# A change to a kernel

A Trainium2 kernel in Tile. Each change is traced through the code before it is run; then its result is given, and at the end why.

## The inputs

From the reference program:

~~~python
D_MODEL = 1024
BATCH = 1
SEQ = 256
DEPTH = 2
CHUNK = 64
MEM_LEN = 256
HEAD_GROUP = 64
A_WIDTH = 384
B_WIDTH = 320
C_WIDTH = 320
MIX_WIDTH = A_WIDTH + B_WIDTH + C_WIDTH
N_MIX_GROUPS = MIX_WIDTH // HEAD_GROUP
C_GROUPS = C_WIDTH // HEAD_GROUP
A_KERNEL = 31
B_KERNEL = 3
GMLP_BLOCK = 128
PROJ_WIDTH = 2 * A_WIDTH + 3 * B_WIDTH + 2 * C_WIDTH
X_HEADS = 4
X_HEAD_DIM = D_MODEL // X_HEADS
D_FF = 2816
N_EXPERTS = 8
TOP_K = 2
D_EXPERT = 3584
N_DENSE = (DEPTH + 1) // 2
N_MOE = DEPTH // 2
EPS = 1e-6
HEAD_DIM = 64
N_HEADS_A = 8
N_HEADS_B = 8
N_KV_HEADS_B = 2
DILATED_BRANCHES = ((128, 1), (512, 4), (2048, 16))
WINDOW_B = 128
REL_BUCKETS = 32
REL_MAX_DIST = 1024
N_REL_HEADS = N_HEADS_A + N_HEADS_B
D_ATTN_IN = (3 * N_HEADS_A + N_HEADS_B + 2 * N_KV_HEADS_B) * HEAD_DIM
D_ATTN_OUT = (N_HEADS_A + N_HEADS_B) * HEAD_DIM
RWKV_HEAD = 64
RWKV_HEADS = D_MODEL // RWKV_HEAD
DECAY_LORA = 64
AAA_LORA = 64
GATE_LORA = 128
D_FF_2 = 4 * D_MODEL
NORM_EPS = 1e-6
def setup_inputs(seed=0):
    out = dict(first_inputs(seed))
    for name, value in second_inputs(seed + 1).items():
        if name != "x":
            out[name + "_2"] = value
    return out
def setup_inputs(seed=0):
    import zlib
    import numpy as np
    out = dict(_drawn_inputs(seed))
    spreads = {}
    factors = {'ln_c_g': 3.19,
     'ln_c_b': 2.718,
     'norm_x_g': 7.948,
     'norm_mem_g': 3.091,
     'attn_sink_2': 8.0,
     'rk_gn_b_2': 5.81,
     'rk_w1_2': 2.864,
     'rk_w2_2': 3.247}
    for name, (base, spread) in spreads.items():
        noise = np.random.default_rng([zlib.crc32(name.encode()), seed]).standard_normal(out[name].shape)
        drawn = base * np.exp(spread * noise) if base else spread * noise
        out[name] = __import__('jax').numpy.asarray(drawn.astype(out[name].dtype))
    for name, factor in factors.items():
        out[name] = (out[name] * factor).astype(out[name].dtype)
    return out
~~~

## The kernel

This version passes the check below. Parts that the changes do not touch are left out, as marked.

~~~python
import math
from contextlib import ExitStack, contextmanager
import numpy as np
import concourse.bass as bass
import concourse.tile as tile
from concourse import mybir
F32 = mybir.dt.float32
F32R = mybir.dt.float32r
I32 = mybir.dt.int32
U32 = mybir.dt.uint32
BF16 = mybir.dt.bfloat16
AF = mybir.ActivationFunctionType
OP = mybir.AluOpType
AX = mybir.AxisListType
PSUM = bass.MemoryType.PSUM
P = 128
D = 1024
KD = 8
S = 256
FF = 2816
E = 8
FE = 3584
NEG = -1e30
# ... lines 24 to 65 left out
class Pack:
    def __init__(self):
        self.at, self.parts, self.n = {}, [], 0
    def add(self, name, a):
        a = np.asarray(a, np.float32).reshape(P, -1)
        self.at[name] = (self.n, self.n + a.shape[1])
        self.parts.append(a)
        self.n += a.shape[1]
    def array(self):
        return np.ascontiguousarray(np.concatenate(self.parts, 1))
def constants():
    c = Pack()
    i = np.arange(P)
    c.add("ident", np.eye(P))
    c.add("ones", np.ones((P, P)))
    c.add("before", (i[:, None] < i[None, :]).astype(np.float32))
    c.add("iota", np.broadcast_to(i[None, :], (P, P)))
    g = np.arange(16)
# ... lines 84 to 89 stand in the diff
    n = ((np.abs(d) <= 64) & ok).astype(int) + ((d % 4 == 0) & ok) + ((d % 16 == 0) & ok)
    bias = np.concatenate([np.tile(np.where(n > 0, np.log(np.maximum(n, 1)), NEG), (8, 1)),
                           np.tile(np.where(np.abs(d) <= 128, 0.0, NEG), (8, 1))])
    j = np.arange(64)
    for d in range(2):
        same = i[:, None] // 64 == i[None, :] // 64
        first = (i[:, None] < i[None, :]) if d == 0 else (i[:, None] > i[None, :])
        c0 = math.exp(-0.5)
# ... lines 98 to 103 stand in the diff
def prepare(inp):
    a = {}
    a["x"] = inp["x"].reshape(S, D)
    a["mem"] = inp["mem"].reshape(S, D)
# ... lines 108 to 110 left out
    for L in range(2):
# ... lines 112 to 115 left out
        a[f"xk{L}"] = tiles_by_columns(inp["w_xkv"][L][:, :D])
        a[f"xv{L}"] = np.ascontiguousarray(inp["w_xkv"][L][:, D:])
# ... lines 118 to 142 left out
    a["rk_l1"] = tiles_by_columns(np.concatenate(
        [cat2(inp[f"rk_{n}1_2"][0]) for n in "wag"], 1))
# ... lines 145 to 166 left out
    a["final_g"] = inp["norm_final_g"].reshape(1, D)
    return a, c.at, f.at
ROWS = {"ffn_g": (0, 1024), "ln_c_g": (1024, 1344), "ln_c_b": (1344, 1664), "gmlp_b": (1664, 2304)}
class K:
    def __init__(self, tc, d, cat, fat, ctx):
# ... lines 172 to 174 left out
        pool = lambda name, bufs=1, **kw: ctx.enter_context(tc.tile_pool(name=name, bufs=bufs, **kw))
        self.const = pool("const")
        self.hp = pool("hp")
        self.sm = pool("sm", 3)
        self.dram = pool("dram", 1, space=bass.MemoryType.DRAM)
        self.ps = pool("ps", 1, space=PSUM)
        self.feats = self.const.tile([P, d["feats"].shape[1]], F32, name="feats")
        self.cons = self.const.tile([P, d["consts"].shape[1]], F32, name="cons")
# ... lines 183 to 190 stand in the diff
            yield
    def load_consts(self):
        self.nc.sync.dma_start(self.cons, self.d["consts"])
        self.nc.sync.dma_start(self.feats, self.d["feats"])
    def c(self, name):
        i, j = self.cat[name]
        return self.cons[:, i:j]
    def f(self, name):
        i, j = self.fat[name]
        return self.feats[:, i:j]
    def bank(self, tag="mm", bufs=2, dt=F32):
        return self.ps.tile([P, 512], dt, name="ps_" + tag, tag=tag, bufs=bufs)
    def rsqrt(self, x, n, scale, eps, op=OP.add):
        nc = self.nc
        v, y, q, m = (self.sm.tile([P, n], F32, name="rs_" + a) for a in "vyqm")
        nc.vector.tensor_scalar(v, x, scale, eps, op0=OP.mult, op1=op)
        nc.vector.tensor_scalar(y.bitcast(I32), v.bitcast(I32), -0.5, float(0x5F3759DF),
                                op0=OP.mult, op1=OP.add)
        nc.vector.tensor_scalar(m, v, -0.5, None, op0=OP.mult)
        for _ in range(3):
            if n <= 2:
                for i in range(n):
                    c = slice(i, i + 1)
                    nc.vector.tensor_scalar(q[:, c], y[:, c], y[:, c], m[:, c], op0=OP.mult, op1=OP.mult)
                for i in range(n):
                    c = slice(i, i + 1)
                    nc.vector.tensor_scalar(y[:, c], q[:, c], 1.5, y[:, c], op0=OP.add, op1=OP.mult)
            else:
                nc.vector.tensor_mul(q, y, y)
                nc.vector.tensor_mul(q, q, m)
                nc.vector.scalar_tensor_tensor(y, q, 1.5, y, op0=OP.add, op1=OP.mult)
        return y
    def row_tile(self, name, ap, n, pool=None, tag=None):
        t = (pool or self.row).tile([P, n], F32, name=name, tag=tag or "row")
        self.nc.sync.dma_start(t, bass.AP(tensor=ap.tensor, offset=ap.offset, ap=[[0, P], [1, n]]))
# ... lines 226 to 229 left out
    def weights(self, ap, shape, gain=None):
        nc = self.nc
        m = math.prod(shape[1:])
        st = self.wst.tile([P, 2048], F32, name="wst")
# ... lines 234 to 239 left out
        per = 1024 // m
# ... lines 241 to 264 left out
    def rows(self, name, k0, n, gain=None):
# ... lines 266 to 271 left out
    def product(self, out, terms, start=True, stop=True):
        n = len(terms) * 3
        i = 0
        for lh, ll, rh, rl in terms:
            for a, b in ((lh, rh), (ll, rh), (lh, rl)):
                self.nc.tensor.matmul(out, a, b, start=start and i == 0, stop=stop and i == n - 1,
                                      skip_group_check=True)
# ... lines 279 to 299 left out
        for k0 in range(0, KD, 2):
# ... lines 301 to 311 left out
        for k0, b in self.turned(h, r):
# ... lines 313 to 318 left out
    def proj_T(self, w, xT, t0, n, evac):
        hi, lo = xT
        for i in range(t0, t0 + n, 2):
            c = min(2, t0 + n - i)
            ws = self.cols(w, i, c)
            b = self.bank().rearrange("p (c s) -> p c s", c=2)
            for j in range(c):
                wh, wl = ws[j]
                self.product(b[:, j], [(wh[:, k], wl[:, k], hi[:, k], lo[:, k])
                                       for k in range(wh.shape[1])])
            evac(i, b[:, :c])
    def accs(self):
        return [[self.bank("acc", 4) for _ in range(2)] for _ in range(2)]
    def down(self, acc, xh, xl, w, k0, n, first, last, gain=None):
# ... lines 333 to 341 left out
    def proj(self, w, xT, gain=None):
        hi, lo = xT
        acc = self.accs()
        for k in range(0, KD, 2):
            self.down(acc, lambda j: hi[:, k + j], lambda j: lo[:, k + j], w, k, 2, k == 0, k == KD - 2,
                      None if gain is None else [gain[:, k + j:k + j + 1] for j in range(2)])
        return acc
# ... lines 349 to 353 left out
    def by_group(self, r):
# ... lines 355 to 358 left out
        rT = self.sm.tile([16, S], F32, name="rT", bufs=2)
        nc.scalar.copy(rT, pt[0:16, :S])
        gT = self.c("groups_T").rearrange("p (k c) -> p k c", k=8)
        for k0 in range(0, 8, 2):
# ... lines 363 to 367 left out
    def mixer(self, h, L, filler):
        nc = self.nc
        ctx = ExitStack()
        with ctx:
            mp = ctx.enter_context(self.tc.tile_pool(name=f"mix{L}", bufs=1, reuse_waits="tile"))
# ... lines 373 to 444 left out
            mu = self.sm.tile([P, 2], F32, name="mu")
# ... lines 446 to 520 left out
        kT = pool.tile([P, KD, S], F32, name="kT", tag="kT", bufs=1)
        v = pool.tile([P, 2, D], F32, name="v", tag="v", bufs=1)
        self.proj_T(f"xk{L}", xT, 0, 8, lambda i, b: nc.scalar.copy(kT[:, i:i + 2], b))
        acc = self.proj(f"xv{L}", xT)
# ... lines 525 to 528 left out
    def cross(self, h, kv, L):
        nc = self.nc
        kT, v = kv
        with ExitStack() as ctx:
            mp = ctx.enter_context(self.tc.tile_pool(name=f"cross{L}", bufs=1, reuse_waits="tile"))
# ... lines 534 to 565 left out
        sm = self.sm.tile([P, n], F32, name="smm")
        nc.vector.reduce_max(mx, s, axis=AX.X)
# ... lines 568 to 574 left out
    def ffn(self, h):
        nc = self.nc
        with ExitStack() as ctx:
            mp = ctx.enter_context(self.tc.tile_pool(name="ffn", bufs=2, reuse_waits="tile"))
# ... lines 579 to 591 left out
    def moe(self, h):
        nc = self.nc
        with ExitStack() as ctx:
            mp = ctx.enter_context(self.tc.tile_pool(name="moe", bufs=1, reuse_waits="tile"))
            xn = mp.tile([P, 2, D], F32, name="xn", tag="oh")
# ... lines 597 to 624 left out
            ev = mp.tile([P, 2], F32, name="ev")
# ... lines 626 to 633 left out
            at = mp.tile([P, 2, E], F32, name="at")
            cb = mp.tile([P, 2, E], F32, name="cb")
# ... lines 636 to 718 left out
    def moe_block(self, mp, e, i, x, acc):
# ... lines 720 to 733 left out
        bt = self.bank("tr")
# ... lines 735 to 739 left out
        for k0 in (0, 2):
# ... lines 741 to 749 left out
    def add_normed(self, up, h, acc, g, tag="u"):
# ... lines 751 to 765 left out
    def bias_table(self, pool):
# ... lines 767 to 770 left out
        row = pool.tile([16, 511], F32, name="relrow", tag="as", bufs=3)
        one = pool.tile([32, 511], F32, name="relone", tag="apT", bufs=2)
# ... lines 773 to 776 left out
        scr = self.dram.tile([16, 511], F32, name="relscr")
        nc.sync.dma_start(scr, row)
        m = pool.tile([P, 16, 384], F32, name="biasm")
        nc.sync.dma_start(m, bass.AP(tensor=scr.tensor, offset=scr.offset, ap=[[1, P], [511, 16], [1, 384]]))
        return m
    def attention(self, h):
        nc = self.nc
        with ExitStack() as ctx:
            mp = ctx.enter_context(self.tc.tile_pool(name="att", bufs=1, reuse_waits="tile"))
# ... lines 786 to 790 left out
            kT = mp.tile([P, 5, S], F32, name="akT")
# ... lines 792 to 814 left out
            oT = (self.xp.tile([P, KD, S], F32R, name="ao_h", tag="xT_h"),
                  self.xp.tile([P, KD, S], F32R, name="ao_l", tag="xT_l"))
            for q in range(8):
                if q % 2 == 0:
                    bo = self.bank("acc", 4).rearrange("p (c s) -> p c s", c=2)
                for half in range(2):
# ... lines 821 to 832 left out
                    sm = self.sm.tile([P, 2], F32, name="asm")
# ... lines 834 to 849 left out
                    bt = self.bank("tr")
# ... lines 851 to 863 left out
    def mlp(self, h, L):
        nc = self.nc
        with ExitStack() as ctx:
            mp = ctx.enter_context(self.tc.tile_pool(name=f"mlp{L}", bufs=2, reuse_waits="tile"))
            xT = self.norm_T(h, self.f(f"norm2_{L}2"))
            acc = self.accs()
            for i in range(0, 32, 2):
# ... lines 871 to 874 left out
                self.proj_T(f"mlp1{L}", xT, i, 2, lambda _, b: nc.scalar.activation(r, b, AF.Relu))
                nc.gpsimd.tensor_mul(q, r, r)
                self.split(ah, al, q)
                self.down(acc, lambda j: ah[:, j], lambda j: al[:, j], f"mlp2{L}", i, 2, i == 0, i == 30)
            self.add_normed(mp, h, acc, self.norm2(L, 3))
# ... lines 880 to 899 stand in the diff
                    b = self.bank("tr")
                    for f in range(2):
                        for c in range(4):
                            cs = slice(f * S + c * 64, f * S + c * 64 + 64)
                            for par in range(2):
                                src = slice(64 - 64 * par, 128 - 64 * par)
                                nc.tensor.matmul(b[64 * par:64 * par + 64, cs], y[src, f0 + f, c],
                                                 self.ident[src, src], start=True, stop=True,
# ... lines 908 to 916 stand in the diff
            gn = self.f("norm2_10")
# ... lines 918 to 962 stand in the diff
                    for cc in range(2):
                        src = slice(cc * 64, cc * 64 + 64)
# ... lines 965 to 1003 stand in the diff
        nc.sync.dma_start(a2, self.d["rk_a2"])
        sg = mp.tile([P, 2, D], F32, name="rsg")
        for t in range(2):
            for hf in range(2):
                cl = slice(hf * 512, (hf + 1) * 512)
# ... lines 1009 to 1017 stand in the diff
            nc.tensor.matmul(b[:, :S], a2[d * 64:d * 64 + 64, f * P:(f + 1) * P], aT[d * 64:d * 64 + 64],
# ... lines 1019 to 1029 stand in the diff
                nc.tensor.matmul(b[:, t * S:(t + 1) * S], sg[:, t, f * P:(f + 1) * P], dec,
                                 start=True, stop=True, skip_group_check=True)
            b4 = b.rearrange("p (t x s) -> p t x s", t=2, x=2)
            e1, e2, e3 = (mp.tile([P, S], F32, name=n, bufs=2) for n in ("e1", "e2", "e3"))
            nc.scalar.activation(e1.rearrange("p (t s) -> p t s", t=2), b4[:, :, 0], AF.Exp)
            nc.scalar.activation(e2.rearrange("p (t s) -> p t s", t=2), b4[:, :, 1], AF.Exp)
            nc.scalar.activation(e3.rearrange("p (t s) -> p t s", t=2), b4[:, :, 1], AF.Exp, scale=-1.0)
# ... lines 1037 to 1083 stand in the diff
        x = lp.tile([P, 32, 32], F32, name="lx")
        tmp = lp.tile([P, 1024], F32, name="lt")
# ... lines 1086 to 1091 stand in the diff
            nc.vector.transpose(n[ps].rearrange("p t s -> p (t s)"),
                                nt[ps, :, t0:t0 + 32].rearrange("p q t -> p t q"))
        for s in (range(31) if d == 0 else range(31, 0, -1)):
            ts = slice(s + 1, 32) if d == 0 else slice(0, s)
            js = slice(0, s + 1) if d == 0 else slice(s, 32)
            nt_, nj = ts.stop - ts.start, js.stop - js.start
            tv = tmp[:, :nt_ * nj].rearrange("p (t j) -> p t j", t=nt_)
# ... lines 1099 to 1217 stand in the diff
        nc = tc.nc
        k.load_consts()
        h = k.hp.tile([P, 2, D], F32, name="h")
        nc.sync.dma_start(h, d["x"].rearrange("(t p) c -> p t c", p=P))
        want = lambda *n: stage is None or stage == "all" or stage in n
        with k.dense("a"):
            if want("mix0", "x0", "f0", "mix1", "x1", "moe", "b1", "l0"):
                block1(k, h, want)
            if want("b1", "all"):
                g = k.row_tile("final", d["final_g"], D)
# ... lines 1228 to 1238 left out
def block1(k, h, want):
    tc, nc, d = k.tc, k.nc, k.d
    with ExitStack() as ctx:
        if want("x0", "x1", "b1", "l0"):
            kp = ctx.enter_context(tc.tile_pool(name="kv", bufs=1, reuse_waits="tile"))
# ... lines 1244 to 1279 left out
~~~

## The check

Each version is built for the chip and then run in the instruction-level simulator with its race detector on. The run must end, and the outputs must be finite and agree with the reference within bounds. A version can fail by a data race, a semaphore race, a deadlock, NaN or inf, wrong values, a read of memory that it has not written, or a refusal by the build. The simulator fills memory that was never written with NaN and refuses most reads of bytes that still belong to an earlier tile. Tile gives a tile its slot at its first write; tiles of one tag take their slots in the order in which the code first writes them, while other ready work may be reordered; a deadlock over slots is found when the kernel is built. The race detector takes semaphore waits and drains, with what follows from them, as order. Queue order serves between TensorE's matmuls and transposes, except in the row-tile case below; on another engine it does not order a compute instruction's write after an earlier compute instruction's read, whatever the distance. It also counts as data races, when nothing orders them, two engines on one PSUM bank and 32-partition quadrant, reads included; two matmuls from different row tiles of one tiling mode into one bank and quadrant; and two Pool instructions in which different Q7 cores both read or both write the same 16 partitions, the cores being counted from each operand's start partition. A wait on an engine's compute instruction covers its earlier compute instructions. Most reads of SBUF or PSUM bytes last written under another tensor's name are refused, padding included.

## Change 1, to the kernel above

~~~diff
--- before.py
+++ after.py
@@ -84,6 +84,10 @@
     ind = np.stack([(g[None, :] == 2 * k + i[:, None] // 64) for k in range(8)], 1)
     c.add("groups", ind.astype(np.float32))
     c.add("groups_T", pad_tile(ind.transpose(2, 1, 0).reshape(16, -1).T.astype(np.float32), P).T)
+    ev = np.zeros((P, 16))
+    for par in range(2):
+        ev[np.arange(8) * 2 + par, par * 8 + np.arange(8)] = 1
+    c.add("even", ev)
     d = np.arange(512) - 255
     buckets = (bucket(d)[None, :] == np.arange(32)[:, None]).astype(np.float32)
     ok = np.abs(d) <= 255
@@ -98,6 +102,7 @@
         c.add(f"decay{d}", np.stack([same & ~first, same & ~first & (i[:, None] != i[None, :])], 1) * c0)
         f = (i[:, None] % 64 < j[None, :]) if d == 0 else (i[:, None] % 64 > j[None, :])
         c.add(f"strict{d}", f.astype(np.float32))
+        c.add(f"nstrict{d}", -f.astype(np.float32))
         c.add(f"upto{d}", (f | (i[:, None] % 64 == j[None, :])).astype(np.float32))
     return c, np.concatenate([buckets, bias.astype(np.float32)])[:, 510::-1]
 HEAD_COLS = np.arange(D).reshape(8, 2, 64).transpose(1, 0, 2).reshape(-1)
@@ -183,8 +188,8 @@
         self.ident = self.c("ident")
         self.uid = 0
     @contextmanager
-    def dense(self, name, st=4, wb=5):
-        pool = self.tc.tile_pool
+    def dense(self, name, st=4, wb=5, side=None):
+        pool = lambda **kw: self.tc.tile_pool(side=side, **kw)
         with pool(name="wst" + name, bufs=st, reuse_waits="tile") as self.wst, pool(name="whp" + name, bufs=wb, reuse_waits="tile") as self.whp, \
                 pool(name="wlp" + name, bufs=wb, reuse_waits="tile") as self.wlp, pool(name="xp" + name, bufs=2, reuse_waits="tile") as self.xp, \
                 pool(name="row" + name, bufs=2, reuse_waits="tile") as self.row, pool(name="wk" + name, bufs=1, reuse_waits="tile") as self.wk:
@@ -880,20 +885,38 @@
     def rwkv(self, h):
         nc, tc = self.nc, self.tc
         with ExitStack() as ctx:
-            rp = ctx.enter_context(tc.tile_pool(name="rw", bufs=1, reuse_waits="tile"))
-            rT, kT, kk = (rp.tile([P, KD, S], F32, name=n) for n in ("rT", "rkT", "kk"))
-            vx = rp.tile([P, KD, 4, 64], F32, name="vx")
-            tT = rp.tile([65, 2, S], F32, name="tT")
-            aT = rp.tile([P, S], F32, name="aT")
-            gT = rp.tile([P, 2, S], F32, name="gT")
-            nc.gpsimd.memset(tT[64:65], 1.0)
-            with self.dense("c", 3, 4):
-                self.rwkv_inputs(h, rT, kT, kk, vx, tT, aT, gT)
-            yp = ctx.enter_context(tc.tile_pool(name="ry", bufs=1, reuse_waits="tile"))
-            y = yp.tile([P, KD, 4, 64], F32, name="ry")
-            for d in range(2):
-                self.rwkv_dir(d, rT, kT, kk, vx, tT, aT, gT, y)
-            with self.dense("d"):
+            pool = lambda ctx, name, side, bufs=1: ctx.enter_context(
+                tc.tile_pool(name=name, bufs=bufs, side=side, reuse_waits="tile"))
+            lp = pool(ctx, "rwl", "left")
+            vx = lp.tile([P, KD, 4, 64], F32, name="vx")
+            gT = lp.tile([P, 2, S], F32, name="gT")
+            y = lp.tile([P, KD, 4, 64], F32, name="ry")
+            scr = self.dram.tile([2, 4, P, KD, 448], F32, name="rwscr")
+            with ExitStack() as left:
+                with ExitStack() as right:
+                    rz = pool(right, "rwz", "right")
+                    rT, z0, z1, rk = (rz.tile([P, KD, S], F32, name=n) for n in ("rT", "z0", "z1", "rk"))
+                    tT = rz.tile([65, 2, S], F32, name="tT")
+                    aT = rz.tile([P, S], F32, name="aT")
+                    nc.gpsimd.memset(tT[64:65], 1.0)
+                    with self.dense("c", 3, 4, "right"):
+                        self.rwkv_inputs(h, rT, z0, z1, rk, vx, tT, aT, gT)
+                    cp = pool(left, "rwc", "left")
+                    nt, xt, pc, bon = ([cp.tile(sh, F32, name=f"{n}{d}") for d in range(2)] for n, sh in (
+                        ("nt", [P, KD * 4, 64]), ("xt", [P, KD * 4, 64]), ("pc", [P, KD, 4]), ("bon", [P, KD, 4])))
+                    ip = pool(left, "rwi", "left")
+                    bp = pool(right, "rwb", "right")
+                    for d in range(2):
+                        self.rwkv_blocks(bp, d, rT, z0, z1, rk, tT, aT, nt[d], pc[d], bon[d], scr)
+                        self.rwkv_inverse(ip, d, nt[d], xt[d])
+                with ExitStack() as right:
+                    kp = pool(right, "rwk", "right")
+                    gw = [self.rwkv_gates(kp, d, vx, gT, bon[d], y) for d in range(2)]
+                    st = [None, None]
+                    for i in range(4):
+                        for d in range(2):
+                            st[d] = self.rwkv_chunk(kp, d, i, st[d], scr, xt[d], pc[d], vx, gw[d], y)
+            with self.dense("d", side="right"):
                 yT = (self.xp.tile([P, KD, S], F32R, name="ry_h", tag="xT_h"),
                       self.xp.tile([P, KD, S], F32R, name="ry_l", tag="xT_l"))
                 for f0 in range(0, KD, 2):
@@ -908,9 +931,10 @@
                                                  skip_group_check=True)
                     self.split(yT[0][:, f0:f0 + 2], yT[1][:, f0:f0 + 2], b.rearrange("p (f s) -> p f s", f=2))
                 self.add_normed(self.wk, h, self.proj("rk_o", yT), self.norm2(1, 1))
-    def rwkv_inputs(self, h, rT, kT, kk, vx, tT, aT, gT):
-        nc = self.nc
-        with self.tc.tile_pool(name="rin", bufs=1, reuse_waits="tile") as mp:
+    def rwkv_inputs(self, h, rT, z0, z1, rk, vx, tT, aT, gT):
+        nc = self.nc
+        lo_, hi_ = slice(0, 64), slice(64, 128)
+        with self.tc.tile_pool(name="rin", bufs=1, side="right", reuse_waits="tile") as mp:
             hT = mp.tile([P, KD, S + 2], F32, name="hT")
             nc.gpsimd.memset(hT[:, :, 0:1], 0.0)
             nc.gpsimd.memset(hT[:, :, S + 1:S + 2], 0.0)
@@ -918,45 +942,64 @@
             for k0, b in self.turned(h, self.rms(h)):
                 for k in range(k0, k0 + 2):
                     nc.scalar.activation(hT[:, k, 1:S + 1], b[:, k - k0], AF.Copy, scale=gn[:, k:k + 1])
-            dp = mp.tile([P, KD, S], F32, name="dp")
-            dn = mp.tile([P, KD, S], F32, name="dn")
-            mid = hT[:, :, 1:S + 1]
-            for k0 in (0, 4):
-                ks = slice(k0, k0 + 4)
-                nc.vector.tensor_sub(dp[:, ks], hT[:, ks, 0:S], mid[:, ks])
-                nc.gpsimd.tensor_sub(dn[:, ks], hT[:, ks, 2:S + 2], mid[:, ks])
             mup = self.f("mu_prev").rearrange("p (c k) -> p c k", c=6)
             mun = self.f("mu_next").rearrange("p (c k) -> p c k", c=6)
-            def mixed(c, eng):
+            mu0 = self.sm.tile([P, 6 * KD], F32, name="mu0", bufs=1)
+            nc.vector.tensor_add(mu0, self.f("mu_prev"), self.f("mu_next"))
+            nc.vector.tensor_scalar(mu0, mu0, -1.0, 1.0, op0=OP.mult, op1=OP.add)
+            mu0 = mu0.rearrange("p (c k) -> p c k", c=6)
+            def mixed(c):
                 hi = self.xp.tile([P, KD, S], F32R, name="mx_h", tag="xT_h")
                 lo = self.xp.tile([P, KD, S], F32R, name="mx_l", tag="xT_l")
                 for k0 in range(0, KD, 4):
                     m = mp.tile([P, 4, S], F32, name="mixt", bufs=2)
+                    n = mp.tile([P, 4, S], F32, name="mixn", bufs=2)
                     for k in range(4):
                         q = k0 + k
-                        eng.scalar_tensor_tensor(m[:, k], dp[:, q], mup[:, c, q:q + 1], mid[:, q],
-                                                 op0=OP.mult, op1=OP.add)
-                        eng.scalar_tensor_tensor(m[:, k], dn[:, q], mun[:, c, q:q + 1], m[:, k],
-                                                 op0=OP.mult, op1=OP.add)
+                        nc.scalar.activation(m[:, k], hT[:, q, 1:S + 1], AF.Copy, scale=mu0[:, c, q:q + 1])
+                        nc.gpsimd.tensor_scalar(n[:, k], hT[:, q, 2:S + 2], mun[:, c, q:q + 1], None, op0=OP.mult)
+                    nc.gpsimd.tensor_add(m, m, n)
+                    for k in range(4):
+                        q = k0 + k
+                        nc.vector.scalar_tensor_tensor(m[:, k], hT[:, q, 0:S], mup[:, c, q:q + 1], m[:, k],
+                                                       op0=OP.mult, op1=OP.add)
                     self.split(hi[:, k0:k0 + 4], lo[:, k0:k0 + 4], m)
                 return hi, lo
-            self.proj_T("rk_k", mixed(2, nc.vector), 0, 8, lambda i, b: nc.scalar.copy(kT[:, i:i + 2], b))
-            self.proj_T("rk_r", mixed(0, nc.vector), 0, 8, lambda i, b: nc.scalar.copy(rT[:, i:i + 2], b))
+            kk = mp.tile([P, KD, S], F32, name="kk")
             kg = self.f("k_k")
             grp = self.c("groups").rearrange("p (k g) -> p k g", k=8)
             pg = self.bank("tr")
-            for k in range(KD):
-                sq = mp.tile([P, S], F32, name="ksq", bufs=2)
-                nc.vector.tensor_scalar(kk[:, k], kT[:, k], kg[:, k:k + 1], None, op0=OP.mult)
-                nc.scalar.activation(sq, kk[:, k], AF.Square)
-                for t in range(2):
-                    nc.tensor.matmul(pg[:, t * 16:(t + 1) * 16], sq[:, t * P:(t + 1) * P], grp[:, k],
-                                     start=k + t == 0, stop=k == KD - 1, skip_group_check=True)
+            def ev_k(i, b):
+                nc.scalar.copy(z1[lo_, i:i + 2], b[lo_])
+                nc.scalar.copy(z0[hi_, i:i + 2], b[hi_])
+                for k in (i, i + 1):
+                    sq = mp.tile([P, S], F32, name="ksq", bufs=2)
+                    nc.vector.tensor_scalar(kk[:, k], b[:, k - i], kg[:, k:k + 1], None, op0=OP.mult)
+                    nc.scalar.activation(sq, kk[:, k], AF.Square)
+                    for t in range(2):
+                        nc.tensor.matmul(pg[:, t * 16:(t + 1) * 16], sq[:, t * P:(t + 1) * P], grp[:, k],
+                                         start=k + t == 0, stop=k == KD - 1, skip_group_check=True)
+            self.proj_T("rk_k", mixed(2), 0, 8, ev_k)
             r = self.rsqrt(pg[:, 0:32], 32, 1.0, 1e-30, op=OP.max)
             nc.vector.tensor_scalar(r, r, 1e12, None, op0=OP.min)
             for k0, pb in self.by_group(r):
-                nc.vector.tensor_mul(kk[:, k0:k0 + 2], kk[:, k0:k0 + 2], pb)
-            acc = self.proj("rk_v", mixed(3, nc.vector))
+                ks = slice(k0, k0 + 2)
+                nc.vector.tensor_mul(z0[lo_, ks], kk[lo_, ks], pb[lo_])
+                nc.vector.tensor_mul(z1[hi_, ks], kk[hi_, ks], pb[hi_])
+            rg = self.f("r_k")
+            def ev_r(i, b):
+                nc.scalar.copy(rT[:, i:i + 2], b)
+                for k in (i, i + 1):
+                    for ps, z in ((lo_, z1), (hi_, z0)):
+                        nc.vector.scalar_tensor_tensor(rk[ps, k], b[ps, k - i], rg[ps, k:k + 1], z[ps, k],
+                                                       op0=OP.mult, op1=OP.mult)
+            self.proj_T("rk_r", mixed(0), 0, 8, ev_r)
+            def ev_w(i, b):
+                for d in range(2):
+                    nc.scalar.activation(tT[0:64, d], b[64 * d:64 * d + 64, 0], AF.Tanh)
+            self.proj_T("rk_l1", mixed(1), 0, 1, ev_w)
+            self.proj_T("rk_l1", mixed(4), 1, 1, lambda i, b: nc.scalar.copy(aT, b[:, 0]))
+            acc = self.proj("rk_v", mixed(3))
             for t in range(2):
                 for hf in range(2):
                     a4 = acc[t][hf].rearrange("p (f q v) -> p f q v", f=4, q=2)
@@ -965,39 +1008,11 @@
                         f4 = slice(hf * 4, hf * 4 + 4)
                         nc.scalar.copy(vx[64:128, f4, 2 * t + cc], a4[src, :, 0])
                         nc.vector.tensor_copy(vx[0:64, f4, 2 * t + cc], a4[src, :, 1])
-            def ev_w(i, b):
-                for d in range(2):
-                    nc.scalar.activation(tT[0:64, d], b[64 * d:64 * d + 64, 0], AF.Tanh)
-            self.proj_T("rk_l1", mixed(1, nc.vector), 0, 1, ev_w)
-            self.proj_T("rk_l1", mixed(4, nc.vector), 1, 1, lambda i, b: nc.scalar.copy(aT, b[:, 0]))
-            self.proj_T("rk_l1", mixed(5, nc.vector), 2, 2,
+            self.proj_T("rk_l1", mixed(5), 2, 2,
                         lambda i, b: nc.scalar.activation(gT, b, AF.Sigmoid))
-    def rwkv_dir(self, d, rT, kT, kk, vx, tT, aT, gT, y):
-        nc, tc = self.nc, self.tc
-        with ExitStack() as ctx:
-            cp = ctx.enter_context(tc.tile_pool(name=f"core{d}", bufs=1, reuse_waits="tile"))
-            m1 = cp.tile([P, KD, 4, 2, P], F32, name="m1")
-            m3 = cp.tile([P, KD, 4, 2, P], F32, name="m3")
-            nt = cp.tile([P, KD * 4, 64], F32, name="nt")
-            pc = cp.tile([P, KD, 4], F32, name="pc")
-            bon = cp.tile([P, KD, 4], F32, name="bon")
-            nc.gpsimd.memset(m1[64:128, :, :, 0, 64:128], 0.0)
-            nc.gpsimd.memset(m1[0:64, :, :, 1, 0:64], 0.0)
-            with ExitStack() as c2:
-                self.rwkv_blocks(c2.enter_context(tc.tile_pool(name=f"blk{d}", bufs=1, reuse_waits="tile")),
-                                 d, rT, kT, kk, tT, aT, m1, m3, nt, pc, bon)
-            with ExitStack() as c2:
-                xp = c2.enter_context(tc.tile_pool(name=f"inv{d}", bufs=1, reuse_waits="tile"))
-                xt = xp.tile([P, KD * 4, P], F32, name="xt")
-                nc.gpsimd.memset(xt, 0.0)
-                with tc.tile_pool(name=f"lane{d}", bufs=1, reuse_waits="tile") as lp:
-                    self.rwkv_inverse(lp, d, nt, xt)
-                oo = cp.tile([P, KD, 4, 64], F32, name="oo")
-                self.rwkv_chain(xp, d, m1, m3, xt, pc, vx, oo)
-            with tc.tile_pool(name=f"out{d}", bufs=1, reuse_waits="tile") as op:
-                self.rwkv_out(op, d, oo, vx, bon, gT, y)
-    def rwkv_blocks(self, mp, d, rT, kT, kk, tT, aT, m1, m3, nt, pc, bon):
-        nc = self.nc
+    def rwkv_blocks(self, mp, d, rT, z0, z1, rk, tT, aT, nt, pc, bon, scr):
+        nc = self.nc
+        lo_, hi_ = slice(0, 64), slice(64, 128)
         w2 = mp.tile([65, D], F32, name="w2")
         nc.sync.dma_start(w2, self.d["rk_w2"][d])
         a2 = mp.tile([P, D], F32, name="a2")
@@ -1009,9 +1024,15 @@
                 b = self.bank()
                 nc.tensor.matmul(b, tT[:, d, t * P:(t + 1) * P], w2[:, cl], start=True, stop=True)
                 nc.scalar.activation(sg[:, t, cl], b, AF.Sigmoid)
-        a0, ka, rk = self.f("a0")[:, d * 8:d * 8 + 8], self.f("k_a"), self.f("r_k")
+        a0, ka = self.f("a0")[:, d * 8:d * 8 + 8], self.f("k_a")
         k1 = self.sm.tile([P, KD], F32, name="k1")
         nc.vector.tensor_scalar(k1, ka, -1.0, 1.0, op0=OP.mult, op1=OP.add)
+        f0, f1, g0, g1 = (self.sm.tile([P, KD], F32, name=n) for n in ("zf0", "zf1", "zg0", "zg1"))
+        for ps, (fa, ga), (fk, gk) in ((lo_, (f0, g0), (f1, g1)), (hi_, (f1, g1), (f0, g0))):
+            nc.vector.memset(fa[ps], 1.0)
+            nc.vector.memset(ga[ps], 0.0)
+            nc.vector.tensor_copy(fk[ps], ka[ps])
+            nc.vector.tensor_copy(gk[ps], k1[ps])
         a = mp.tile([P, KD, S], F32, name="ra")
         for f in range(KD):
             b = self.bank()
@@ -1019,11 +1040,10 @@
                              start=True, stop=True)
             nc.scalar.activation(a[:, f], b[:, :S], AF.Sigmoid, bias=a0[:, f:f + 1])
         dec = self.c(f"decay{d}")
-        strict, upto = self.c(f"strict{d}"), self.c(f"upto{d}")
-        grp = self.c("groups")[:, 0:2]
-        pbon = self.bank("acc", 4)
-        ch = lambda t, ps: t.rearrange("p (c s) -> p c s", c=4)[ps]
-        lo_, hi_ = slice(0, 64), slice(64, 128)
+        strict, nstrict, upto = self.c(f"strict{d}"), self.c(f"nstrict{d}"), self.c(f"upto{d}")
+        grp = self.c("groups").rearrange("p (k g) -> p k g", k=8)
+        pbon = self.bank("tr")
+        ch = lambda t: t.rearrange("p (c s) -> p c s", c=4)
         for f in range(KD):
             b = self.bank()
             for t in range(2):
@@ -1037,47 +1057,50 @@
             i0 = 0 if d == 0 else 63
             b5 = b.rearrange("p (t x c s) -> p t x c s", t=2, x=2, c=2)
             nc.scalar.activation(pc[:, f].rearrange("p (t c) -> p t c", t=2), b5[:, :, 0, :, i0], AF.Exp, scale=-1.0)
-            bb, kd, q = (mp.tile([P, S], F32, name=n, bufs=2) for n in ("bb", "kd", "q"))
-            nc.gpsimd.tensor_mul(bb, kk[:, f], a[:, f])
-            nc.gpsimd.tensor_scalar(kd, a[:, f], ka[:, f:f + 1], k1[:, f:f + 1], op0=OP.mult, op1=OP.add)
-            nc.gpsimd.tensor_mul(kd, kd, kT[:, f])
-            nc.gpsimd.tensor_scalar(q, rT[:, f], rk[:, f:f + 1], None, op0=OP.mult)
-            nc.gpsimd.tensor_mul(q, q, kd)
+            mt = mp.tile([P, 4, 448], F32, name="mt", bufs=2)
+            bk = mp.tile([P, 4, 2, 64], F32, name="bk", bufs=2)
+            aw, t0 = ([mp.tile([P, S], F32, name=f"{n}{x}", bufs=2) for x in range(2)] for n in ("aw", "zt"))
+            for x, (z, fx, gx) in enumerate(((z0, f0, g0), (z1, f1, g1))):
+                nc.scalar.activation(aw[x], a[:, f], AF.Identity, scale=fx[:, f:f + 1], bias=gx[:, f:f + 1])
+                nc.gpsimd.tensor_mul(t0[x], z[:, f], e3)
+                nc.vector.tensor_mul(bk[:, :, x], ch(aw[x]), ch(t0[x]))
+            q = mp.tile([P, S], F32, name="q", bufs=2)
+            nc.scalar.activation(q, a[:, f], AF.Identity, scale=ka[:, f:f + 1], bias=k1[:, f:f + 1])
+            nc.gpsimd.tensor_mul(q, q, rk[:, f])
+            nc.tensor.matmul(pbon[0:16, :S], grp[:, f], q, start=f == 0, stop=f == KD - 1, skip_group_check=True)
+            nc.vector.tensor_mul(mt[lo_, :, 0:64], ch(z0[lo_, f]), ch(e1[lo_]))
+            nc.vector.tensor_mul(mt[hi_, :, 64:128], ch(z1[hi_, f]), ch(e1[hi_]))
+            nc.gpsimd.tensor_mul(mt[:, :, 128:192], ch(rT[:, f]), ch(e2))
+            bt = self.bank("tr").rearrange("p (c x s) -> p x c s", x=2, c=4)
             for c in range(4):
-                for par in range(2):
-                    nc.tensor.matmul(pbon[64 - 64 * par:128 - 64 * par, f * 4 + c:f * 4 + c + 1],
-                                     q[:, c * 64:(c + 1) * 64], grp[:, par:par + 1],
+                nc.tensor.transpose(bt[:, :, c], bk[:, c].rearrange("p x s -> p (x s)"), self.ident)
+            for par, ps, other in ((0, lo_, hi_), (1, hi_, lo_)):
+                g = self.bank("acc", 4).rearrange("p (c s) -> p c s", c=4)
+                for c in range(4):
+                    bkc = bk[ps, c].rearrange("p x s -> p (x s)")
+                    step = 128 - 64 * par
+                    m = mt[ps, c, 64 * par:64 * par + 64]
+                    m = bass.AP(tensor=m.tensor, offset=m.offset, ap=[list(m.ap[0]), [step, 2], [1, 64]])
+                    nc.tensor.matmul(g[:, c].rearrange("p (x s) -> p x s", x=2), bkc, m,
                                      start=True, stop=True, skip_group_check=True)
-            bk = mp.tile([P, 4, 2, 64], F32, name="bk", bufs=2)
-            for par, ps in ((0, lo_), (1, hi_)):
-                ac = slice(0, 64) if par == 0 else slice(64, 128)
-                rc = slice(64, 128) if par == 0 else slice(0, 64)
-                nc.vector.scalar_tensor_tensor(m1[ps, f, :, par, ac], ch(kk[:, f], ps), -1.0, ch(e1, ps),
-                                               op0=OP.mult, op1=OP.mult)
-                nc.vector.tensor_mul(m1[ps, f, :, par, rc], ch(rT[:, f], ps), ch(e2, ps))
-                nc.vector.tensor_mul(bk[ps, :, par], ch(bb, ps), ch(e3, ps))
-                nc.vector.tensor_mul(bk[ps, :, 1 - par], ch(kd, ps), ch(e3, ps))
-            bt = self.bank("tr")
-            for par, ps in ((0, lo_), (1, hi_)):
-                g = self.bank("acc", 4)
-                for c in range(4):
-                    nc.tensor.matmul(g[:, c * P:(c + 1) * P], bk[ps, c].rearrange("p x s -> p (x s)"),
-                                     m1[ps, f, c, par], start=True, stop=True, skip_group_check=True)
-                    nc.tensor.transpose(bt[:, (par * 4 + c) * 64:(par * 4 + c + 1) * 64],
-                                        bk[ps, c].rearrange("p x s -> p (x s)"), self.ident[ps, ps])
-                g = g.rearrange("p (c x) -> p c x", c=4)
-                ac = slice(0, 64) if par == 0 else slice(64, 128)
-                oc = slice(64, 128) if par == 0 else slice(0, 64)
-                other = hi_ if par == 0 else lo_
-                nc.vector.tensor_mul(nt[ps, f * 4:f * 4 + 4], g[ps, :, ac],
-                                     strict[ps, None, :].to_broadcast([64, 4, 64]))
-                nc.vector.tensor_mul(m1[other, f, :, par, ac], g[other, :, ac],
+                wc, oc = slice(64 * par, 64 * par + 64), slice(256 + 128 * par, 320 + 128 * par)
+                nc.vector.tensor_mul(nt[ps, f * 4:f * 4 + 4], g[ps, :, 0:64],
+                                     nstrict[ps, None, :].to_broadcast([64, 4, 64]))
+                nc.vector.tensor_mul(mt[other, :, wc], g[other, :, 0:64],
                                      strict[other, None, :].to_broadcast([64, 4, 64]))
-                nc.vector.tensor_mul(m3[:, f, :, par, oc], g[:, :, oc],
-                                     upto[:, None, :].to_broadcast([P, 4, 64]))
-                nc.scalar.copy(m3[:, f, :, par, ac],
-                               bt[:, par * 256:par * 256 + 256].rearrange("p (c s) -> p c s", c=4))
-        nc.vector.tensor_copy(bon, pbon[:, :32].rearrange("p (f c) -> p f c", f=KD))
+                nc.vector.tensor_mul(mt[:, :, oc], g[:, :, 64:128], upto[:, None, :].to_broadcast([P, 4, 64]))
+            m = mt[:, :, 192:448].rearrange("p c (x y s) -> p x c y s", x=2, y=2)
+            nc.scalar.copy(m[:, :, :, 0], bt)
+            nc.sync.dma_start(scr[d, :, :, f].rearrange("c p x -> p c x"), mt)
+        bs = self.sm.tile([16, S], F32, name="bs", bufs=1)
+        nc.scalar.copy(bs, pbon[0:16, :S])
+        b = self.bank()
+        for par in range(2):
+            for c in range(4):
+                nc.tensor.matmul(b[64 - 64 * par:128 - 64 * par, c * KD:(c + 1) * KD],
+                                 bs[:, c * 64:(c + 1) * 64], self.c("even")[0:16, par * KD:(par + 1) * KD],
+                                 start=True, stop=True, skip_group_check=True)
+        nc.vector.tensor_copy(bon.rearrange("p f c -> p c f"), b[:, :32].rearrange("p (c f) -> p c f", c=4))
     def rwkv_inverse(self, lp, d, nt, xt):
         nc = self.nc
         n = lp.tile([P, 32, 32], F32, name="ln")
@@ -1086,6 +1109,10 @@
         nc.gpsimd.memset(x, 0.0)
         xf = x.rearrange("p t j -> p (t j)")
         nc.gpsimd.memset(bass.AP(tensor=xf.tensor, offset=xf.offset, ap=[list(xf.ap[0]), [33, 32]]), 1.0)
+        a, b = (0, 1) if d == 0 else (1, 0)
+        pr = lambda par, w: slice(64 * par + 32 * w, 64 * par + 32 * w + 32)
+        for par in range(2):
+            nc.gpsimd.memset(xt[pr(par, b), :, 32 * a:32 * a + 32], 0.0)
         for i in range(4):
             ps = slice(32 * i, 32 * i + 32)
             t0 = 32 * (i % 2)
@@ -1099,119 +1126,132 @@
             nc.vector.tensor_mul(tv, n[:, ts, s:s + 1].to_broadcast([P, nt_, nj]),
                                  x[:, s:s + 1, js].to_broadcast([P, nt_, nj]))
             nc.vector.tensor_add(x[:, ts, js], x[:, ts, js], tv)
-        a, b = (0, 1) if d == 0 else (1, 0)
+        xd = lp.tile([P, 32, 32], F32, name="lxd")
         xn = lp.tile([P, 32, 32], F32, name="lxn", tag="lt")
+        nc.vector.transpose(xd.rearrange("p q t -> p t q"), x.rearrange("p t j -> p (t j)"))
+        nc.vector.transpose(xn.rearrange("p q j -> p j q"), x.rearrange("p t j -> p j t"))
         for i in range(4):
             ps = slice(32 * i, 32 * i + 32)
-            nc.vector.transpose(xt[ps, :, 32 * i:32 * i + 32].rearrange("p q t -> p t q"),
-                                x[ps].rearrange("p t j -> p (t j)"))
-            if i % 2 == a:
-                nc.vector.transpose(xn[ps].rearrange("p q j -> p j q"),
-                                    x[ps].rearrange("p t j -> p j t"))
+            nc.scalar.copy(xt[ps, :, 32 * (i % 2):32 * (i % 2) + 32], xd[ps])
         zs = lp.tile([P, 32, 32], F32, name="lz", tag="ln")
+        cb = slice(32 * b, 32 * b + 32)
         for q0 in (0, 16):
             z = self.bank()
             for par in range(2):
-                pa, pb = (slice(64 * par + 32 * w, 64 * par + 32 * w + 32) for w in (a, b))
+                pa, pb = pr(par, a), pr(par, b)
                 for q in range(16):
-                    nc.tensor.matmul(z[pb, q * 32:(q + 1) * 32], nt[pa, q0 + q, 32 * b:32 * b + 32],
+                    nc.tensor.matmul(z[pb, q * 32:(q + 1) * 32], nt[pa, q0 + q, cb],
                                      xn[pa, q0 + q], start=True, stop=True, skip_group_check=True)
                 nc.scalar.copy(zs[pb, q0:q0 + 16], z[pb].rearrange("p (q j) -> p q j", q=16))
             z = self.bank()
             for par in range(2):
-                pa, pb = (slice(64 * par + 32 * w, 64 * par + 32 * w + 32) for w in (a, b))
-                cb = slice(64 * par + 32 * b, 64 * par + 32 * b + 32)
+                pa, pb = pr(par, a), pr(par, b)
                 for q in range(16):
-                    nc.tensor.matmul(z[pa, q * 32:(q + 1) * 32], zs[pb, q0 + q], xt[pb, q0 + q, cb],
+                    nc.tensor.matmul(z[pa, q * 32:(q + 1) * 32], zs[pb, q0 + q], xd[pb, q0 + q],
                                      start=True, stop=True, skip_group_check=True)
                 nc.scalar.copy(xt[pa, q0:q0 + 16, cb], z[pa].rearrange("p (q j) -> p q j", q=16))
-    def rwkv_chain(self, xp, d, m1, m3, xt, pc, vx, oo):
-        nc = self.nc
-        lo_, hi_ = slice(0, 64), slice(64, 128)
-        sides = ((0, lo_, hi_), (1, hi_, lo_))
-        order = range(4) if d == 0 else range(3, -1, -1)
-        rs = None
-        for i, c in enumerate(order):
-            if rs is None:
-                rs = xp.tile([P, KD, 2, 64], F32, name="rs", bufs=2)
-                for par, own, other in sides:
-                    nc.gpsimd.memset(rs[own, :, par], 0.0)
-            ru = xp.tile([P, KD, 2, 64], F32, name="ru", bufs=2)
-            for par, own, other in sides:
-                nc.gpsimd.tensor_copy(rs[other, :, par], vx[other, :, c])
-                nc.gpsimd.tensor_copy(ru[other, :, par], vx[other, :, c])
-            w = xp.tile([P, KD, 64], F32, name="rw", bufs=2)
-            o1 = xp.tile([P, KD, 64], F32, name="ro1", bufs=2)
-            for f0 in (0, 4):
-                fs = slice(f0, f0 + 4)
-                p1 = self.bank("acc", 4).rearrange("p (f q v) -> p f q v", f=4, q=2)
-                for f in range(4):
-                    for par in range(2):
-                        nc.tensor.matmul(p1[:, f, par], m1[:, f0 + f, c, par], rs[:, f0 + f, par],
-                                         start=True, stop=True, skip_group_check=True)
-                for par, own, other in sides:
-                    nc.scalar.copy(w[own, fs], p1[own, :, par])
-                    nc.vector.tensor_copy(o1[other, fs], p1[other, :, par])
-            p2 = self.bank().rearrange("p (f v) -> p f v", f=KD)
-            for f in range(KD):
-                nc.tensor.matmul(p2[:, f], xt[:, f * 4 + c], w[:, f], start=True, stop=True, skip_group_check=True)
-            for par, own, other in sides:
-                nc.scalar.copy(ru[own, :, par], p2[own])
-            rn = xp.tile([P, KD, 2, 64], F32, name="rs", bufs=2) if i < 3 else None
-            for f0 in (0, 4):
-                fs = slice(f0, f0 + 4)
-                p3 = self.bank("acc", 4).rearrange("p (f q v) -> p f q v", f=4, q=2)
-                for f in range(4):
-                    for par in range(2):
-                        nc.tensor.matmul(p3[:, f, par], m3[:, f0 + f, c, par], ru[:, f0 + f, par],
-                                         start=True, stop=True, skip_group_check=True)
-                for par, own, other in sides:
-                    if rn is not None:
-                        cn = order[i + 1]
-                        t = xp.tile([P, 4, 64], F32, name="rt", bufs=2)
-                        nc.vector.tensor_add(t[own], rs[own, fs, par], p3[own, :, par])
-                        nc.vector.tensor_mul(rn[own, fs, par], t[own],
-                                             pc[own, fs, cn:cn + 1].to_broadcast([64, 4, 64]))
-                    nc.vector.tensor_add(oo[other, fs, c], o1[other, fs], p3[other, :, par])
-            rs = rn
-    def rwkv_out(self, xp, d, oo, vx, bon, gT, y):
-        nc = self.nc
-        g2 = xp.tile([P, D], F32, name="g2")
+    def rwkv_gates(self, kp, d, vx, gT, bon, y):
+        nc = self.nc
+        g2 = kp.tile([P, D], F32, name="g2")
         nc.sync.dma_start(g2, self.d["rk_g2"][d])
         gn = []
         for i in range(2):
-            t = xp.tile([P, 512], F32, name=f"gn{i}")
+            t = kp.tile([P, 512], F32, name=f"gn{i}")
             for q in range(2):
                 ap = self.d["rk_gn"][i:i + 1, q]
                 nc.sync.dma_start(t[64 * q:64 * q + 64],
                                   bass.AP(tensor=ap.tensor, offset=ap.offset, ap=[[0, 64], [1, 512]]))
-            gn.append(t.rearrange("p (f v) -> p f v", f=KD)[:, :, None].to_broadcast([P, KD, 4, 64]))
-        mu = self.sm.tile([P, 32], F32, name="gmu")
-        b32 = lambda t: t.rearrange("p (f c) -> p f c", f=KD)[:, :, :, None].to_broadcast([P, KD, 4, 64])
-        sq = xp.tile([P, KD, 4, 64], F32, name="gsq")
-        nc.vector.reduce_sum(mu.rearrange("p (f c) -> p f c", f=KD), oo, axis=AX.X)
-        nc.vector.tensor_scalar(mu, mu, 1.0 / 64, None, op0=OP.mult)
-        nc.vector.tensor_sub(oo, oo, b32(mu))
-        nc.scalar.activation(sq, oo, AF.Square)
-        va = self.sm.tile([P, 32], F32, name="gva")
-        nc.vector.reduce_sum(va.rearrange("p (f c) -> p f c", f=KD), sq, axis=AX.X)
-        r = self.rsqrt(va, 32, 1.0 / 64, 64e-5)
-        nc.vector.tensor_mul(oo, oo, b32(r))
-        nc.vector.tensor_mul(oo, oo, gn[0])
-        nc.vector.tensor_add(oo, oo, gn[1])
-        nc.gpsimd.tensor_mul(sq, vx, bon[:, :, :, None].to_broadcast([P, KD, 4, 64]))
-        nc.vector.tensor_add(oo, oo, sq)
+            gn.append(t.rearrange("p (f v) -> p f v", f=KD))
+        gw = kp.tile([P, KD, 4, 64], F32, name=f"gw{d}")
         for c in range(4):
+            vb = kp.tile([P, KD, 64], F32, name="vb", bufs=2)
+            nc.gpsimd.tensor_mul(vb, vx[:, :, c], bon[:, :, c:c + 1].to_broadcast([P, KD, 64]))
+            nc.gpsimd.tensor_add(vb, vb, gn[1])
             b = self.bank()
             for par in range(2):
                 nc.tensor.matmul(b[64 - 64 * par:128 - 64 * par], gT[:, d, c * 64:(c + 1) * 64],
                                  g2[:, par * 512:par * 512 + 512], start=True, stop=True, skip_group_check=True)
             b = b.rearrange("p (f v) -> p f v", f=KD)
+            nc.vector.tensor_mul(gw[:, :, c], gn[0], b)
             if d == 0:
-                nc.vector.tensor_mul(y[:, :, c], oo[:, :, c], b)
+                nc.vector.tensor_mul(y[:, :, c], vb, b)
             else:
-                nc.vector.tensor_mul(oo[:, :, c], oo[:, :, c], b)
-                nc.vector.tensor_add(y[:, :, c], y[:, :, c], oo[:, :, c])
+                nc.vector.tensor_mul(vb, vb, b)
+                nc.gpsimd.tensor_add(y[:, :, c], y[:, :, c], vb)
+        return gw
+    def rwkv_chunk(self, kp, d, i, prev, scr, xt, pc, vx, gw, y):
+        nc = self.nc
+        lo_, hi_ = slice(0, 64), slice(64, 128)
+        sides = ((0, lo_, hi_), (1, hi_, lo_))
+        order = range(4) if d == 0 else range(3, -1, -1)
+        c = order[i]
+        mc = kp.tile([P, KD, 448], F32, name="mc", bufs=3)
+        nc.sync.dma_start(mc, scr[d, c])
+        rs = kp.tile([P, KD, 2, 64], F32, name=f"rs{d}")
+        ru = kp.tile([P, KD, 2, 64], F32, name=f"ru{d}")
+        st = kp.tile([P, KD, 64], F32, name=f"st{d}", bufs=2)
+        if prev is None:
+            nc.gpsimd.memset(st, 0.0)
+            for par, own, other in sides:
+                nc.gpsimd.memset(rs[own, :, par], 0.0)
+        else:
+            t = prev
+            pcb = pc[:, :, c:c + 1].to_broadcast([P, KD, 64])
+            for par, own, other in sides:
+                nc.vector.tensor_mul(rs[own, :, par], t[own], pcb[own])
+            if i < 3:
+                nc.gpsimd.tensor_mul(st, t, pcb)
+        for par, own, other in sides:
+            nc.scalar.copy(rs[other, :, par], vx[other, :, c])
+            nc.scalar.copy(ru[other, :, par], vx[other, :, c])
+        pw = self.bank("acc", 4).rearrange("p (f v) -> p f v", f=KD)
+        for f in range(KD):
+            for par, own, other in sides:
+                nc.tensor.matmul(pw[own, f], mc[:, f, 64 * par:64 * par + 64], rs[:, f, par],
+                                 start=True, stop=True, skip_group_check=True)
+        w = kp.tile([P, KD, 64], F32, name=f"rw{d}")
+        nc.scalar.activation(w, pw, AF.Copy, scale=-1.0)
+        po = self.bank("tr").rearrange("p (f v) -> p f v", f=KD)
+        pu = self.bank("acc", 4).rearrange("p (f v) -> p f v", f=KD)
+        for f in range(KD):
+            for par, own, other in sides:
+                nc.tensor.matmul(pu[own, f], xt[own, f * 4 + c], w[own, f], start=True, stop=True,
+                                 skip_group_check=True)
+        for f in range(KD):
+            for par, own, other in sides:
+                nc.tensor.matmul(po[other, f], mc[own, f, 128:192], rs[own, f, par], start=f == 0, stop=False,
+                                 skip_group_check=True)
+        for par, own, other in sides:
+            nc.scalar.copy(ru[own, :, par], pu[own])
+        nxt = None
+        if i < 3:
+            ps = self.bank("acc", 4).rearrange("p (f v) -> p f v", f=KD)
+            for f in range(KD):
+                for par, own, other in sides:
+                    s0 = 192 + 128 * par
+                    nc.tensor.matmul(ps[own, f], mc[:, f, s0:s0 + 64], ru[:, f, par], start=True, stop=True,
+                                     skip_group_check=True)
+            nxt = kp.tile([P, KD, 64], F32, name=f"sn{d}")
+            nc.vector.tensor_add(nxt, st, ps)
+        for f in range(KD):
+            for par, own, other in sides:
+                s0 = 256 + 128 * par
+                nc.tensor.matmul(po[other, f], mc[:, f, s0:s0 + 64], ru[:, f, par], start=False, stop=True,
+                                 skip_group_check=True)
+        b8 = lambda t: t[:, :, None].to_broadcast([P, KD, 64])
+        mu, va = (self.sm.tile([P, KD], F32, name=n) for n in ("gmu", "gva"))
+        o, sq = (kp.tile([P, KD, 64], F32, name=n, bufs=2) for n in ("ro", "rq"))
+        nc.vector.reduce_sum(mu, po, axis=AX.X)
+        nc.vector.tensor_scalar(mu, mu, 1.0 / 64, None, op0=OP.mult)
+        nc.vector.tensor_sub(o, po, b8(mu))
+        nc.scalar.activation(sq, o, AF.Square)
+        nc.vector.reduce_sum(va, sq, axis=AX.X)
+        r = self.rsqrt(va, KD, 1.0 / 64, 64e-5)
+        nc.vector.tensor_mul(o, o, b8(r))
+        eng = nc.gpsimd if i < 3 else nc.vector
+        eng.tensor_mul(o, o, gw[:, :, c])
+        eng.tensor_add(y[:, :, c], y[:, :, c], o)
+        return nxt
 def body(tc, d, cat, fat, stage=None):
     with ExitStack() as ctx:
         k = K(tc, d, cat, fat, ctx)
~~~

### Trace

1. The hunks, in order.
- `constants`: packs `even` (16 columns) and `nstrict{d}` (64 columns, twice).
- `dense`: takes `side`.
- `rwkv`: left pools `rwl`, `rwc`, `rwi`; right pools `rwz`, `rwb`, `rwk`; DRAM tile `rwscr`; chunks interleave `d`.
- `rwkv_inputs`: `mixed` runs on three engines; `z0`, `z1`, `rk` replace `kT`, `kk`; `pg` is filled from the evacuation callback.
- `rwkv_blocks`: `mt` of 448 columns goes to `scr`; `pbon` moves to tag `tr`; `even` gives `bon`.
- `rwkv_inverse`: 128-partition transposes, `xt` of 64 columns.
- `rwkv_gates` and `rwkv_chunk` replace chain and out.

2. Constants. `ev[2k+par, par*8+k] = 1`. `pbon[0:16]` sums over f with `grp[:, f]`, so row 2f+half holds that head. The product of `bs[:, c*64:...]` (K=16, M=64) with `even[0:16, par*8:...]` puts head 2f+par at column c*8+f, on partitions 64-127 for par 0. The final copy reads `(c f)` into `p c f`, and the layout matches.

3. Do `z0` and `z1` get all their bytes? `ev_k` writes `z1[lo_]` and `z0[hi_]` for i=0,2,4,6. The `by_group` loop writes `z0[lo_, ks]` and `z1[hi_, ks]`. `ev_r` runs after both and reads only the k halves. Every partition is covered. Each Vector operation here has one PSUM input, and no GpSimd operation touches PSUM.

4. `pg` has `start` only at k=0,t=0. Its t=1 and k>0 matmuls find bits cleared across the bank, so they overwrite first; the Trainium skill's PSUM page allows exactly this with disjoint columns. The t=0 columns of k=1 then add. `proj_T` uses tag `mm`, so nothing clears `pg` between callbacks. `rsqrt` reads it before the next use of the result.

5. `mixed`: m = hT*(1-mup-mun), n = next*mun, m += n, then Vector adds prev*mup. This equals mid + mup(prev-mid) + mun(next-mid). `mu0` is fully written before use, and the edge columns of `hT` are memset.

6. Factor tiles. For `lo_`, f0/g0 are 1/0 and f1/g1 are ka/k1; for `hi_` they swap. `aw[0]` therefore multiplies kk on the low half and k on the high half. All four tiles are written on both halves.

7. Is `mt` fully written before its DMA? Columns 0:64 low come from z0 and high from g of par 0. Columns 64:128 high come from z1 and low from g of par 1. 128:192 is `rT*e2`. 256:320 and 384:448 come from `oc`, 192:256 and 320:384 from `bt`. All 448 columns are covered. The hand AP starts at 0 with step 128 for par 0 and at 64 with step 64 for par 1; both reach 128:192, and both ranges are written before the matmul.

8. Can tag `tr` deadlock? `pbon` keeps one of two slots over eight trips while `bt` needs a slot each trip. The scheduler takes slots from a free pool; each `bt` is released by its `nc.scalar.copy` and the next takes that slot. The removed `pbon` held one of four `acc` slots across sixteen `g` tiles, which a strict rotation could not have allowed. No cycle appears.

9. Signs. The old a-part carried -1. Now `nstrict` gives the same `nt`, the `mt` a-parts are positive, and `w = -pw` restores the sign over both terms.

10. Inverse. A 128-partition Vector transpose acts on each 32x32 block separately, so partition group i gets what the sliced call gave. `xt`: rows b/columns a are memset, both diagonals are copied from `xd`, rows a/columns b come from z. All four blocks are written in each half. `xn` takes `tmp`'s slot after the recurrence, and `zs` that of `n`. The second product reads `zs[pb]` and `xd[pb]`, both written.

11. Chunk, i=0: `st` and `rs[own]` are zero, `rs[other]` and `ru[other]` come from vx. For i=1, `rs[own]` and `st` are prev times pc of this chunk, the same state as (rs+p3)*pc[cn]. At i=3 `st` is neither written nor read, and no `sn` is made. `ru[own]` is copied from `pu` before the K=128 matmuls read it. d=1 takes c=3,2,1,0.

12. Does `po` accumulate properly? At f=0, par 0 clears quadrants 2-3 and par 1 clears 0-1. For f=1..7 start is False and bits are clear: overwrite. The second pass adds at every f, and no start enters that bank between. The 64-row tiles write opposite halves; the second pass has K=128, another tiling mode. `pu` pairs each row tile with its own half. No same-mode row tiles meet in one quadrant.

13. Ordering through DRAM. `scr[d, :, :, f]` is written by eight DMAs, and `scr[d, c]` is read as [128,8,448]. The Trainium skill says queue placement does not order these and a completion semaphore must; `scr` is a pool tile, so its write-read dependency is tracked. The written region covers every byte read.

14. Slots. `sn{d}` has one buffer: its old readers (`rs`, `st` products) precede the new write. `rs`, `ru`, `rw` likewise end before the next chunk's writes. `po` for d=0 and d=1 uses the two `tr` slots, and each drains without needing the other. PSUM stays at 2+4+2 banks.

15. Gates: y starts as (v*bon+gn1)*gate, d=1 adds its own, and o*gn0*gate follows in the chunks. This matches the old algebra.

16. Space. Blocks phase: left 18+32+16 KiB, right 35+58, about 159 plus constants. Chunk phase: 66 plus about 110, plus constants. The inputs phase grows about 16 KiB over before, with `z1`, `rk`, `y`, `mixn` against `dp` and `dn`; parts of the dense pools are left out, so its total cannot be formed. Sides close in stack order: `rwb`, `rwz` before `rwi`, `rwc`.

17. No fault follows from the printed lines. The riskiest new access is the second pass into `po`, closed by `start=f == 0` in each half with no later start; next is the DRAM round trip, closed by the tracked tile. What remains is the inputs-phase space and the builder's view of `side=None`. The forecast is a pass.

Verdict before the run: it passes the check (chance of passing: 77 in 100).

### Result

The version passed the check.

## Why change 1 passed

A near version failed with a data race:

~~~text
PsumBankConflict: PSUM bank conflict (core 0): PE WRITE(ps_tr_28066) and the earlier PE WRITE(ps_tr_28066) both use PSUM bank 0, partitions 0-31, and nothing orders them: the earlier instruction is PE instruction #10869 and engine PE is only synchronized with PE instructions through #10857. PSUM collision: two Tensor Engine matmuls from different row tiles (stationary operands at SBUF partitions 0 and 64, tiling mode 64x128) write the same PSUM bank quadrant (partitions 0-127 and 0-127) without ordering. The PE array runs different row tiles of one tiling mode concurrently; on trn2 this is NRT error 1004 (PSUM_COLLISION) at 4 or more fp32 columns per matmul and silently wrong sums at 1-2 col [cut]
~~~

From that version to this one:

~~~diff
--- before.py
+++ after.py
@@ -1072,5 +1072,7 @@
             nc.vector.tensor_mul(mt[hi_, :, 64:128], ch(z1[hi_, f]), ch(e1[hi_]))
             nc.gpsimd.tensor_mul(mt[:, :, 128:192], ch(rT[:, f]), ch(e2))
-            bt = self.bank("tr").rearrange("p (x c s) -> p x c s", x=2, c=4)
+            bt = self.bank("tr").rearrange("p (c x s) -> p x c s", x=2, c=4)
+            for c in range(4):
+                nc.tensor.transpose(bt[:, :, c], bk[:, c].rearrange("p x s -> p (x s)"), self.ident)
             for par, ps, other in ((0, lo_, hi_), (1, hi_, lo_)):
                 g = self.bank("acc", 4).rearrange("p (c s) -> p c s", c=4)
@@ -1082,5 +1084,4 @@
                     nc.tensor.matmul(g[:, c].rearrange("p (x s) -> p x s", x=2), bkc, m,
                                      start=True, stop=True, skip_group_check=True)
-                    nc.tensor.transpose(bt[:, par, c], bkc, self.ident[ps, ps])
                 wc, oc = slice(64 * par, 64 * par + 64), slice(256 + 128 * par, 320 + 128 * par)
                 nc.vector.tensor_mul(nt[ps, f * 4:f * 4 + 4], g[ps, :, 0:64],
@@ -1219,5 +1220,5 @@
         for f in range(KD):
             for par, own, other in sides:
-                nc.tensor.matmul(po[other, f], mc[own, f, 128:192], rs[own, f, par], start=True, stop=False,
+                nc.tensor.matmul(po[other, f], mc[own, f, 128:192], rs[own, f, par], start=f == 0, stop=False,
                                  skip_group_check=True)
         for par, own, other in sides:
~~~

The place that broke most easily is the row tiling of the transposes into `bt`. The near version ran `nc.tensor.transpose(bt[:, par, c], bkc, self.ident[ps, ps])` for both halves. Each call has 64 contraction rows, starting at SBUF partition 0 or 64, and 128 output partitions. That is the message's "tiling mode 64x128", with both row tiles writing all partitions of one `ps_tr` bank and nothing ordering them.

The rule is in the check's text, the message and the Trainium skill's PSUM page: TensorE queue order does not serve across row tiles of one tiling mode that write one bank and quadrant.

The kernel before the change also transposed by halves into one bank. There the ScalarE copy of `bt[:, par * 256:par * 256 + 256]` stood inside the `par` loop, so the second half had to follow a read that waited for the first. The change moves that copy after the loop.

Now `nc.tensor.transpose(bt[:, :, c], bk[:, c]..., self.ident)` uses all 128 rows, so no second row tile exists. The paired `g` matmuls still use two row tiles but take separate `acc` banks.

The near version also had `start=True` at every `f` for `po`. By the PSUM page's zero-region rule, each would clear the bits of earlier columns, and the second pass would overwrite them for f=0 to 6. `start=f == 0` prevents that. The near run stopped earlier, so this effect is not run.

On a chip. No chip run of this version is shown, and a pass in the simulator leaves that open.

The trace in hindsight. Step 4 is false in one detail: of the matmuls without `start` into `pg`, only the one at k=0, t=1 finds its bits clear and overwrites. The two matmuls of each k>0 together write the same 32 columns, find the bits set and add, as the sum over k needs; the step's conclusion that `pg` accumulates correctly stands. Step 12 decided the `po` half: one clear per output half, then overwriting, then accumulation. It also tested row tiles for `po` and `pu`, but no step asked that of `bt`, whose ordering copy had left the `par` loop; step 7 checked only its columns and step 8 only its slots. The reasons for a pass therefore omit the access that failed in the near version. The result settles for this build the doubts of steps 16 and 17, the inputs-phase space and `side=None`, which rested on left-out lines and unseen builder behaviour. It also settles the free-pool reasoning of step 8 and the tracked `scr` of step 13.

To carry over. When an evacuation copy moves out of a loop whose TensorE writes share a PSUM bank, check whether those writes come from different row tiles, because that copy may have been their only ordering. For groups in disjoint columns of one bank and quadrant, check that no later `start` falls between a group's first and last matmul.
